# A change to a kernel

A Trainium2 kernel in raw Bass. Each change is traced through the code before it is run; then its result is given, and at the end why.

## The inputs

From the reference program:

~~~python
D_MODEL = 1024
BATCH = 1
SEQ = 512
DEPTH = 2
GRID_W = 64
CTX_LEN = 256
MLA_HEADS = 8
QK_NOPE = 64
QK_ROPE = 32
V_HEAD = 64
Q_LORA = 384
KV_LORA = 256
AXIS_ROPE = QK_ROPE // 2
ROPE_BASE = 10000.0
Q_BLOCK = 128
FNET_GROUPS = 4
FNET_GROUP_W = 64
FNET_W = FNET_GROUPS * FNET_GROUP_W
HYENA_W = 256
HYENA_CONV = 3
FILTER_EMB = 33
FILTER_ORDER = 64
DECAY_TARGET = 1e-2
FAST_DECAY_PCT = 0.3
SLOW_DECAY_PCT = 1.5
MLA_W = MLA_HEADS * V_HEAD
MIX_W = MLA_W + FNET_W + HYENA_W
OFF_Q = 0
OFF_KV = OFF_Q + Q_LORA
OFF_KR = OFF_KV + KV_LORA
OFF_F = OFF_KR + QK_ROPE
OFF_H = OFF_F + FNET_W
IN_W = OFF_H + 3 * HYENA_W
D_FF = 4 * D_MODEL
N_MOD = 6
EPS = 1e-6
N_MIXERS = 2
N_A_LAYERS = (DEPTH + 1) // 2
N_B_LAYERS = DEPTH // 2
HG_EXPAND = 128
HG_HEADS = D_MODEL // HG_EXPAND
HG_KDIM = HG_EXPAND
HG_VDIM = D_MODEL // HG_HEADS
HG_CHUNK = 32
ATT_HEAD_DIM = 128
ATT_HEADS = D_MODEL // ATT_HEAD_DIM
DILATED_GROUPS = ((128, 1), (512, 4), (2048, 16))
ROPE_THETA = 500000.0
def setup_inputs(seed=0):
    out = dict(first_inputs(seed))
    for name, value in second_inputs(seed + 1).items():
        if name != "x":
            out[name + "_2"] = value
    return out
def setup_inputs(seed=0):
    import zlib
    import numpy as np
    out = dict(_drawn_inputs(seed))
    spreads = {}
    factors = {'ctx': 3.389,
     'norm1_g': 2.864,
     'q_norm_g': 8.0,
     'kv_norm_g': 7.142,
     'hy_conv_b': 8.0,
     'hy_b1': 8.0,
     'hy_freq': 8.0,
     'hy_b2': 8.0}
    for name, (base, spread) in spreads.items():
        noise = np.random.default_rng([zlib.crc32(name.encode()), seed]).standard_normal(out[name].shape)
        drawn = base * np.exp(spread * noise) if base else spread * noise
        out[name] = jnp.asarray(drawn.astype(out[name].dtype))
    for name, factor in factors.items():
        out[name] = (out[name] * factor).astype(out[name].dtype)
    return out
~~~

## The kernel

This version passes the check below. Parts that the changes do not touch are left out, as marked.

~~~python
import itertools
import math
from contextlib import ExitStack, contextmanager
import numpy as np
import concourse.bass as bass
from concourse import mybir
F32 = mybir.dt.float32
F32R = mybir.dt.float32r
I32 = mybir.dt.int32
ALU = mybir.AluOpType
ACT = mybir.ActivationFunctionType
AX = mybir.AxisListType.X
P = 128
D = 1024
KD = D // P
LX, LC = 512, 256
T = LX + LC
X_COLS, C_COLS = (0, LX), (LX, T)
DEPTH = 2
EPS = 1e-6
HEADS, NOPE, ROPE, VDIM = 8, 64, 32, 64
QK = NOPE + ROPE
# ... lines 23 to 48 left out
    def __init__(self, nc, name, step=1):
        self.sem = nc.alloc_semaphore(name)
        self.step, self.start, self.sent = step, 0, 0
        self.turn = None
# ... lines 53 to 56 left out
    def at(self, n):
        value = (self.start + n) * self.step
        return value if self.turn is None else value + self.turn[0] * (self.turn[1] * self.step)
# ... lines 60 to 65 left out
class Signals:
# ... lines 67 to 92 left out
        self.landed = signal("landed", "tables_landed", 16)
# ... lines 94 to 116 left out
    def landing(self, name):
        return self.called(name, 16)
# ... lines 119 to 131 left out
    def stage(self, nc, own=False):
        before = list(self.named)
# ... lines 134 to 141 left out
    def loop(self, nc, n, **per_turn):
        before = {s: s.start for s in self.all()}
# ... lines 144 to 157 left out
    def __init__(self, ctx, nc, name, shape):
        self.hi = ctx.enter_context(nc.sbuf_tensor(name + "_hi", shape, F32R))
        self.lo = ctx.enter_context(nc.sbuf_tensor(name + "_lo", shape, F32R))
        self.parts = (self.hi, self.lo)
class SplitAt:
    def __init__(self, nc, name, shape, at):
        size = 4 * shape[1] * shape[2]
        self.hi = nc.alloc_sbuf_tensor_at(name + "_hi", shape, F32R, offset=at)
        self.lo = nc.alloc_sbuf_tensor_at(name + "_lo", shape, F32R, offset=at + size)
        self.parts = (self.hi, self.lo)
class Side:
    def __init__(self, w, s, c0, n, bias):
        self.w, self.s, self.c0, self.n, self.bias = w, s, c0, n, bias
class Unit:
    def __init__(self, src, kt, n, jobs):
        self.src, self.kt, self.n, self.jobs = src, kt, n, jobs
    def place(self, slot):
        return slot[:, 0:self.kt * self.n].rearrange("p (k n) -> p k n", k=self.kt)
    def pieces(self, slot):
        if not isinstance(self.src, tuple):
            return [(self.place(slot), self.src)]
        to = self.place(slot).rearrange("p k (s n) -> p s k n", s=2)
        return [(to[:, s], src) for s, src in enumerate(self.src)]
class Job:
    def __init__(self, w, a, acts, kt, m, n, engine, evac, kind="keep", hidden=None, dst=None, needs=(),
                 after=(), weights_first=True, square=None, where=None, make=None, taken=None, unit=None,
                 ready=None):
        self.where = where
        self.unit, self.ready = unit, ready or {}
        self.make, self.taken = make, taken
        self.w, self.a, self.acts, self.kt, self.m, self.n = w, a, acts, kt, m, n
        self.engine, self.evac, self.kind, self.hidden, self.dst = engine, evac, kind, hidden, dst
        self.needs, self.after, self.weights_first = needs, after, weights_first
        self.square, self.wide, self.sums, self.by_pool, self.slow = square, None, None, False, False
def cut(w, r0, r1, c0, n=UNIT, jobs=()):
    src = w[r0:r1, bass.ds(c0, n)].rearrange("(k p) n -> p k n", p=P)
# ... lines 194 to 197 left out
    for at in itertools.chain((BEFORE,), main):
# ... lines 199 to 213 left out
    def gpsimd(self, pool):
        yield from ()
class Region:
    def __init__(self, S, M, slots, banks):
        self.S, self.M, self.slots, self.banks = S, M, slots, banks
        self.jobs, self.units, self.sides, self.taken = [], [], [], {}
        self.landed, self.loaded = [0] * RING, M.loaded
        M.loaded = 0
        self.held, self.slot_turn = {}, -1
        self.group_of = {}
        self.count = {"act": 0, "dve": 0}
        self.halved, self.n_wide, self.n_sums, self.last_sums = {}, 0, 0, None
        self.n_split = self.n_square = self.turn = self.norms = self.norm_batches = self.posts = self.blocks_split = 0
# ... lines 227 to 263 left out
        self.banks, self.turn = banks, 0
# ... lines 265 to 274 left out
    def wait_done(self, eng, j):
        done = self.S.by_act if j.engine == "act" else self.S.by_dve
        eng.wait_ge(done.sem, done.at(j.nth))
    def sync(self, sp):
        S, M = self.S, self.M
# ... lines 280 to 287 left out
    def products(self, pe, j, k0, k1, base, share, cols=None, ready=None):
        S, M = self.S, self.M
# ... lines 290 to 339 left out
        S = self.S
# ... lines 341 to 352 left out
        S = self.S
# ... lines 354 to 368 left out
        S, M = self.S, self.M
# ... lines 370 to 381 left out
        S, M, unit = self.S, self.M, self.units[u]
        landed = S.weights[u % RING]
# ... lines 384 to 388 left out
        S, M = self.S, self.M
# ... lines 390 to 438 left out
        S, M, unit = self.S, self.M, self.units[u]
# ... lines 440 to 443 left out
        S, M = self.S, self.M
# ... lines 445 to 481 left out
    def emit(self, nc, ahead=()):
        self.M.loaded = len(ahead)
        with self.S.stage(nc) as block:
            @block.sync
            def _(sp):
                weave(self.sync(sp), [s.sync(sp) for s in self.sides])
                for u, unit in enumerate(ahead):
                    sp.wait_ge(self.S.w_lo.sem, self.S.w_lo.at(len(self.units)))
                    for to, src in unit.pieces(self.M.ring[:, u, :]):
                        sp.dma_start(to, src).then_inc(*self.S.weights[u].one)
# ... lines 492 to 503 left out
class NormThread(Thread):
    SUM_BANK = 7
    def __init__(self, R, src, a, b, width, scale, bias, split, start, squares, limit, gains=0, lag=1):
        self.S, self.M, self.src, self.a, self.b, self.width = R.S, R.M, src, a, b, width
        self.scale, self.bias, self.split, self.start, self.squares = scale, bias, split, start, squares
        self.limit, self.gains, self.lag = limit, gains, lag
        self.kk = 1024 // (b - a)
        self.n_batches = KD // self.kk
        self.first, self.batch0 = R.norms, R.norm_batches
        R.norms += 1
        R.norm_batches += self.n_batches if split else 0
        R.sides.append(self)
    def needs(self):
        return {i * self.kk: [(self.S["norm_lo"], self.batch0 + i + 1)] for i in range(self.n_batches)}
    def at(self, step):
        return self.start + min(self.lag + step, self.limit)
# ... lines 520 to 526 left out
        S, M, n = self.S, self.M, self.first
# ... lines 528 to 535 left out
        M, a, b = self.M, self.a, self.b
# ... lines 537 to 542 left out
        S = self.S
# ... lines 544 to 547 left out
    def high_parts(self, act, step, pace=0.5):
        S, a, b = self.S, self.a, self.b
        for i in range(self.n_batches):
# ... lines 551 to 561 left out
            act.activation(self.split.hi[:, ks, a:b], scr, ACT.Copy).then_inc(*S["norm_hi"].one)
    def product(self, dve, i):
        S, a, b = self.S, self.a, self.b
# ... lines 565 to 569 left out
        S = self.S
# ... lines 571 to 574 left out
        S, a, b = self.S, self.a, self.b
# ... lines 576 to 595 left out
    def __init__(self, R, sides, residual_at, *args):
        self.sides, self.wides, self.residual_at = sides, R.n_wide, residual_at
        super().__init__(R, *args)
# ... lines 599 to 601 left out
        S, M, n, a, b = self.S, self.M, self.first, self.a, self.b
# ... lines 603 to 616 left out
        S, M, a, b = self.S, self.M, self.a, self.b
# ... lines 618 to 634 left out
        S, M, a, b = self.S, self.M, self.a, self.b
# ... lines 636 to 652 left out
    def __init__(self, R, y, last, *args):
        self.y, self.last, self.sums = y, last, R.n_sums
        self.post = R.posts
        R.posts += 1
        super().__init__(R, *args)
# ... lines 658 to 660 left out
        S, M, n, a, b = self.S, self.M, self.post, self.a, self.b
# ... lines 662 to 675 left out
        S, M, n = self.S, self.M, self.post
# ... lines 677 to 689 left out
        S, M, n, a, b = self.S, self.M, self.post, self.a, self.b
# ... lines 691 to 702 left out
        S, M, n, a, b = self.S, self.M, self.post, self.a, self.b
# ... lines 704 to 711 left out
        S = self.S
# ... lines 713 to 715 left out
        S, n = self.S, self.post
# ... lines 717 to 735 left out
class LeaveThread(Thread):
    def __init__(self, R, B, dst, border, half, start):
        self.R, self.S, self.M, self.tok, self.dst, self.border, self.start = R, R.S, R.M, B.tokens, dst, border, start
        self.half = half
        self.items = [(2 * half + t, kh) for t in range(2) for kh in range(2)]
        self.banks = (0, 1, 2, 3) if half else (6,) * 4
        self.former = [R.taken[b] for b in self.banks] if half else []
        self.n0 = 4 * half
        R.sides.append(self)
    def engine(self, i):
        return "act" if i % 2 else "dve"
    def kept(self, eng, n):
# ... lines 748 to 751 left out
        S, M = self.S, self.M
        for i, ((t, kh), bank) in enumerate(zip(self.items, self.banks)):
# ... lines 754 to 764 left out
        S, M = self.S, self.M
# ... lines 766 to 768 left out
    def scalar(self, act):
        for i in (1, 3):
            yield self.start + i // 2
            to, src = self.keep(act, i)
            act.activation(to, src, ACT.Copy).then_inc(*self.S["left_by_act"].one)
    def vector(self, dve):
        for i in (0, 2):
            yield self.start + i // 2
            to, src = self.keep(dve, i)
            dve.tensor_copy(to, src).then_inc(*self.S["left_by_dve"].one)
    def sync(self, sp):
        S = self.S
# ... lines 781 to 787 left out
class SplitThread(Thread):
    def __init__(self, R, blocks, split, lo, hi, start, made=()):
        self.made = made
        self.S, self.blocks, self.split, self.lo, self.hi, self.start = R.S, blocks, split, lo, hi, start
        self.first = R.blocks_split
        R.blocks_split += len(blocks)
        R.sides.append(self)
    def needs(self):
        return {k: [(self.S["block_lo"], self.first + n + 1)] for n, (k, _) in enumerate(self.blocks)}
    def scalar(self, act):
# ... lines 798 to 800 left out
        for k, block in self.blocks:
            act.activation(self.split.hi[:, k, self.lo:self.hi], block, ACT.Copy).then_inc(*self.S["block_hi"].one)
    def vector(self, dve):
        S = self.S
# ... lines 805 to 809 left out
class SideThread(Thread):
    TURN_BANKS = (6, 5)
    WIDE = 512
    def __init__(self, R, plan, sw, sa, start, pitch, gains, lag=2, free=()):
        self.S, self.M, self.plan, self.sw, self.sa = R.S, R.M, plan, sw, sa
        self.gains, self.lag, self.free = gains, lag, free
        self.times, self.done = [start], [0]
        for side, _ in plan:
            self.times.append(self.times[-1] + pitch[side.n - 1])
            self.done.append(self.done[-1] + (KD - 1) * side.n)
        self.quiet = []
        R.sides += [self, SideStore(self)]
    def at(self, u, k):
        at = self.times[u] + (self.times[u + 1] - self.times[u]) * k / KD
        for a, b in self.quiet:
            at += b - a if at > a else 0
        return at
# ... lines 827 to 830 left out
    def sync(self, sp):
        S, n = self.S, 4 * len(self.plan)
        for i in range(n):
# ... lines 834 to 841 left out
            elif i >= 2:
                sp.wait_ge(S.side_step.sem, S.side_step.at(self.done[former] + (2 * r + 2) * self.plan[former][0].n))
# ... lines 844 to 847 left out
        S, M = self.S, self.M
# ... lines 849 to 860 left out
    def vector(self, dve):
        S, M = self.S, self.M
        for u, (side, _) in enumerate(self.plan):
            for k in range(KD):
# ... lines 865 to 871 left out
                for c in range(side.n):
# ... lines 873 to 877 left out
                    else:
                        dve.wait_ge(S.side_step.sem, S.side_step.at(self.done[u] + (k - 1) * side.n + c + 1))
# ... lines 880 to 884 left out
    def __init__(self, side):
        self.side = side
    def vector(self, dve):
        S, M, sides = self.side.S, self.side.M, self.side
# ... lines 889 to 915 left out
def norm(nc, S, M, src, kt, width, groups, out, scale, bias=None, split=None, k0=0, add=None, summed=None):
# ... lines 917 to 919 left out
    with S.stage(nc) as block:
        @block.scalar
        def _(act):
# ... lines 923 to 934 left out
            for k in range(kt if add is None else 0):
# ... lines 936 to 943 left out
                if split:
                    act.wait_ge(S.scaled.sem, S.scaled.at(k + 1))
                    act.activation(split.hi[:, k0 + k, lo:hi], M.f[:, k % 2, 0:w], ACT.Copy).then_inc(*S.hi.one)
# ... lines 947 to 999 left out
def px_cut(io, l, c0, jobs=()):
# ... lines 1001 to 1034 left out
def run_braided(nc, S, threads):
    with S.stage(nc, own=True) as block:
# ... lines 1037 to 1043 left out
        def _(act):
            braid([t.scalar(act) for t in threads])
        @block.vector
        def _(dve):
            braid([t.vector(dve) for t in threads])
        @block.gpsimd
        def _(pool):
            braid([t.gpsimd(pool) for t in threads])
class BankOwners:
    def __init__(self, M):
        self.M, self.owner = M, {}
    def claim(self, pe, bank, *freed):
        for sig, n in self.owner.pop(bank, ()):
            pe.wait_ge(sig.sem, sig.at(n))
        self.owner[bank] = freed
class MixerBuffers:
    def __init__(self, nc, S, M, io, l, base):
        self.nc, self.S, self.M, self.io, self.l = nc, S, M, io, l
        self.banks = BankOwners(M)
        self.last = l == DEPTH - 1
# ... lines 1064 to 1073 stand in the diff
        self.swap = sb("mx_swap", [P, P], 93)
        self.conv = sb("mx_conv", [P, 2, LX], 93.5)
        self.turned = sb("mx_roped", [P, LX], 97.5)
        self.chan = sb("mx_chan", [P, 2 * P], 88)
        self.probs = [M.sq[:, :, :].rearrange("p a n -> p (a n)").rearrange("p (k q) -> p k q", k=6),
                      sb("mx_probs", [P, 6, 2 * P], 80)]
        self.m = sb("mx_m", [P, 2, HY], 86)
        self.flat = M.ps[:, :, :].rearrange("p a b -> p (a b)")
    def tables(self, side, nt):
        def sb(name, shape, kb):
# ... lines 1084 to 1089 stand in the diff
        self.t_in, self.t_ch, self.t_tok, self.before = t_in, t_ch, t_tok, before
        self.tok = sb("mx_tok", [P, self.nt, 2, length], 64)
        self.ab = sb("mx_ab", [P, self.nt, 2, 2, P], 80)
        self.ch0 = before.ch0 + before.nt if before else 0
        self.f0 = before.f0 + 2 if before else 0
        self.landed = 1 + (before is not None)
    def sync(self, sp):
        X, S = self.X, self.X.S
        yield self.t_in
        if not self.before:
            sp.dma_start(X.chan[:, :], X.io["fnet_channels"]).then_inc(*S.landing("channels_landed").one)
        else:
            sp.wait_ge(S["fourier_acc"].sem, S["fourier_acc"].at(self.f0))
        sp.dma_start(self.tok[:, :, :, :], X.io[f"fnet_tokens_{self.length}"])\
            .then_inc(*S.landing("token_tables_landed").one)
    def tensor(self, pe):
        X, S, M, nt, lo = self.X, self.X.S, self.X.M, self.nt, self.lo
        yield self.t_ch
        if not self.before:
            pe.wait_ge(S.landing("channels_landed").sem, S.landing("channels_landed").at(1))
# ... lines 1110 to 1116 left out
        for f in range(2):
# ... lines 1118 to 1128 left out
            mm.then_inc(*S["fourier_acc"].one)
    def vector(self, dve):
        S, M = self.X.S, self.X.M
        yield self.t_ch + 0.5
        if self.before:
            dve.wait_ge(S["fourier_acc"].sem, S["fourier_acc"].at(self.f0))
# ... lines 1135 to 1138 left out
    def scalar(self, act):
        S, M = self.X.S, self.X.M
        for f in range(2):
            yield self.t_tok[f] + 1
            act.wait_ge(S["fourier_acc"].sem, S["fourier_acc"].at(self.f0 + f + 1))
            act.activation(M.p[:, 6 + f, self.lo:self.lo + self.length], M.ps[:, self.banks[f], 0:self.length],
                           ACT.Copy).then_inc(*S["fourier_out"].one)
class LatentThread(Thread):
    def __init__(self, X, t_kv, t_q):
        self.X, self.t_kv, self.t_q = X, t_kv, t_q
        groups = [X_COLS] if X.last else [X_COLS, C_COLS]
        M = X.M
        self.parts = [(3, 2, KV_LORA, [X_COLS, C_COLS], lambda i: M.f[:, i, :], (4, 5), M.rs[:, :], "kv_norm_g"),
                      (0, 3, Q_LORA, groups, lambda i: X.q_squares[:, i, :], (6, 7), M.sq[:, 0, :], "q_norm_g")]
    def scalar(self, act):
        X, S, M = self.X, self.X.S, self.X.M
        yield 0.1
        for k0, n, _, groups, squares, _, _, _ in self.parts:
            w = groups[-1][1]
            for i in range(n):
                act.activation(squares(i)[:, 0:w], M.p[:, k0 + i, 0:w], ACT.Square).then_inc(*S["latent_sq"].one)
        yield self.t_kv + 0.5
        act.preload_act_table_set("natural_log")
        for part, (_, _, width, groups, _, banks, rs, _) in enumerate(self.parts):
# ... lines 1163 to 1170 left out
    def tensor(self, pe):
        X, S, M = self.X, self.X.S, self.X.M
        done = 0
        for part, (_, n, _, groups, squares, banks, _, _) in enumerate(self.parts):
# ... lines 1175 to 1177 left out
            for i in range(n):
                done += 1
                pe.wait_ge(S["latent_sq"].sem, S["latent_sq"].at(done))
# ... lines 1181 to 1184 left out
    def vector(self, dve):
        X, S, M = self.X, self.X.S, self.X.M
        for part, (k0, n, _, groups, _, _, rs, gain) in enumerate(self.parts):
# ... lines 1188 to 1190 left out
            for i in range(n):
                c = M.p[:, k0 + i, 0:w]
                dve.scalar_tensor_tensor(c, c, M.col(gain, X.l, i), rs[:, 0:w], ALU.mult, ALU.mult)\
                    .then_inc(*S["latent"].one)
class ValueThread(Thread):
    BANKS = (2, 3, 4, 5)
    def __init__(self, X, t_in, start):
        self.X, self.t_in, self.start = X, t_in, start
# ... lines 1199 to 1217 stand in the diff
        X, S, M = self.X, self.X.S, self.X.M
        for t in range(T // P):
            yield self.start + 1.8 * (t + 1)
            act.wait_ge(S["values_acc"].sem, S["values_acc"].at(t + 1))
            act.activation(X.v[:, t, :], M.ps[:, self.BANKS[t % 4], :], ACT.Copy).then_inc(*S["values_kept"].one)
class KeyRopeThread(Thread):
    BANK = 6
    def __init__(self, X, t_in, start):
        self.X, self.t_in, self.start = X, t_in, start
    def sync(self, sp):
        X, S = self.X, self.X.S
        yield self.t_in
        landed = S.landing("rope_landed")
        tables = X.io["rope_tables"]
        sp.dma_start(X.swap[:, :], X.io["rope_swap"]).then_inc(*landed.one)
        sp.dma_start(X.rope[NOPE:QK, :, :], tables[NOPE:QK]).then_inc(*landed.one)
        sp.dma_start(X.rope[QK:P, 1, :], tables[NOPE:QK, 1]).then_inc(*landed.one)
    def tensor(self, pe):
        X, S, M = self.X, self.X.S, self.X.M
        yield self.start
        landed = S.landing("rope_landed")
        pe.wait_ge(landed.sem, landed.at(3))
        X.banks.claim(pe, self.BANK, (S["key_rope_part"], 1))
        pe.matmul(M.ps[0:QK, self.BANK, :], X.swap[0:QK, 0:QK], M.p[0:QK, 5, 0:LX], start=True, stop=True)\
            .then_inc(*S["key_swapped"].one)
    def vector(self, dve):
        X, S, M = self.X, self.X.S, self.X.M
        yield self.start + 0.5
        r = slice(NOPE, QK)
        landed = S.landing("rope_landed")
        dve.wait_ge(landed.sem, landed.at(3))
        dve.wait_ge(S["key_swapped"].sem, S["key_swapped"].at(1))
        dve.tensor_tensor(X.turned[r, :], M.ps[r, self.BANK, :], X.rope[r, 1, :], ALU.mult)\
            .then_inc(*S["key_rope_part"].one)
# ... lines 1252 to 1313 stand in the diff
        X, S, M, h = self.X, self.X.S, self.X.M, self.head
        bank, q = self.banks[0], X.q[h % 2]
        scale = 1.0 / math.sqrt(QK)
# ... lines 1317 to 1323 stand in the diff
            dve.wait_ge(S["key_roped"].sem, S["key_roped"].at(4))
        part = S["head_rope_part"]
        dve.scalar_tensor_tensor(X.turned[r, :], M.ps[s, bank, :], scale, X.rope[s, 1, :], ALU.mult, ALU.mult)\
# ... lines 1327 to 1330 left out
        dve.tensor_tensor(q[r, 0:LX], q[r, 0:LX], X.turned[r, :], ALU.add).then_inc(*S["head_roped"].one)
class QueryWeights(Thread):
    def __init__(self, X, t_in):
        self.X, self.t_in = X, t_in
    def sync(self, sp):
        X, S = self.X, self.X.S
        yield self.t_in
        for k in range(3):
            src = X.io["w_uq"][X.l][k * P:(k + 1) * P, :].rearrange("p (h n) -> p h n", n=QK)
            sp.dma_start(X.wq[:, k, :, 0:QK], src).then_inc(*S.landing("w_uq_landed").one)
    def gpsimd(self, pool):
        X, S = self.X, self.X.S
        yield self.t_in + 1
        landed = S.landing("w_uq_landed")
# ... lines 1345 to 1347 left out
        for half in range(2):
            to, src = slice(8 * half, 8 * half + 8), slice(8 - 8 * half, 16 - 8 * half)
            o = pool.tensor_copy(halves(QK)[:, :, :, to], halves(NOPE)[:, :, :, src])
        o.then_inc(*S["w_uq_swapped"].one)
class AttendThread(Thread):
    S_BANK, T_BANK, Y_BANK = 0, 3, 5
    def __init__(self, X, start, width):
        self.X, self.start, self.width = X, start, width
        self.units = []
        for h in range(HEADS):
            self.units += [(h, i * 2 * P, 0, T) for i in range(2)] + ([] if X.last else [(h, LX, LX, LC)])
    def at(self, u, inside):
        return self.start + u * self.width + inside
# ... lines 1361 to 1363 left out
    def tensor(self, pe):
        X, S, M, units = self.X, self.X.S, self.X.M, self.units
        t_ps = X.flat[:, self.T_BANK * 512:self.T_BANK * 512 + T]
        def scores(u):
            h, q0, k0, w = units[u]
            if u == 0:
                for bank in (0, 1, 2):
                    X.banks.claim(pe, bank)
                pe.wait_ge(S["key_roped"].sem, S["key_roped"].at(4))
# ... lines 1373 to 1377 left out
            for i in range(2):
                a = 0
                while a < w:
                    at = i * w + a
                    n = min(w - a, 512 - at % 512)
                    mm = pe.matmul(X.flat[:, at:at + n], X.q[h % 2][0:QK, q0 + i * P:q0 + (i + 1) * P],
                                   X.k[h % 2][0:QK, k0 + a:k0 + a + n], start=True, stop=True)
                    a += n
            mm.then_inc(*S.scores.one)
        def turn(u, i):
            w = units[u][3]
            n = 2 * u + i
            pe.wait_ge(S.probs.sem, S.probs.at(n + 1))
            if n:
                pe.wait_ge(S.probs_t.sem, S.probs_t.at(n))
            else:
                for bank in (3, 4):
                    X.banks.claim(pe, bank)
# ... lines 1396 to 1398 left out
        def values(u):
            h, _, k0, w = units[u]
# ... lines 1401 to 1403 left out
            else:
                X.banks.claim(pe, self.Y_BANK)
                pe.wait_ge(S["values_kept"].sem, S["values_kept"].at(T // P))
            for j in range(w // P):
                mm = pe.matmul(M.ps[0:VDIM, self.Y_BANK, 0:2 * P], X.v[:, k0 // P + j, h * VDIM:(h + 1) * VDIM],
# ... lines 1409 to 1420 left out
    def scalar(self, act):
        X, S, M, units = self.X, self.X.S, self.X.M, self.units
        t_ps = X.flat[:, self.T_BANK * 512:self.T_BANK * 512 + T]
        def keep(u, i):
# ... lines 1425 to 1428 left out
            if i == 0 and u == 1:
                act.wait_ge(S["fourier_acc"].sem, S["fourier_acc"].at(2 if X.last else 4))
            act.activation(X.probs[u % 2][:, 0:w // P, i * P:(i + 1) * P],
                           t_ps[:, 0:w].rearrange("p (k q) -> p k q", q=P), ACT.Copy).then_inc(*S.probs_t.one)
# ... lines 1433 to 1452 left out
    def vector(self, dve):
        X, S, M, units = self.X, self.X.S, self.X.M, self.units
# ... lines 1455 to 1468 left out
        def store(u):
# ... lines 1470 to 1472 left out
            if h >= 4 and u % X.per_head == 0 and h % 2 == 0:
                dve.wait_ge(S["hyena_out"].sem, S["hyena_out"].at(2 if X.last else 4))
# ... lines 1475 to 1488 left out
class HyenaThread(Thread):
    def __init__(self, X, sb, lo, length, t_in, t_conv, t_z, t_f, t_b, before=None):
        self.X, self.lo, self.length, self.nt, self.before = X, lo, length, length // P, before
# ... lines 1492 to 1506 left out
    def sync(self, sp):
        X, S = self.X, self.X.S
# ... lines 1509 to 1511 left out
        landed = S.landing("hyena_tables_landed")
# ... lines 1513 to 1515 left out
        sp.wait_ge(S["fourier_acc"].sem, S["fourier_acc"].at(2 if X.last else 4))
        if self.before:
            sp.wait_ge(S["hyena_mixed"].sem, S["hyena_mixed"].at(self.f0))
        sp.dma_start(self.kf[:, :, :, :], X.filters[X.l, self.length]).then_inc(*S.landing("hyena_kf_landed").one)
    def tensor(self, pe):
        X, S, M, nt, length = self.X, self.X.S, self.X.M, self.nt, self.length
# ... lines 1522 to 1529 left out
        for f in range(nt):
            yield self.t_f[f]
            bank = 6 + f % 2
            if f == 0:
                landed = S.landing("hyena_tables_landed")
                pe.wait_ge(landed.sem, landed.at(4 if self.before else 2))
# ... lines 1536 to 1555 left out
        S, M = self.X.S, self.X.M
# ... lines 1557 to 1565 left out
        X, S, M, n = self.X, self.X.S, self.X.M, self.length
# ... lines 1567 to 1573 left out
    def vector(self, dve):
        X, S, M = self.X, self.X.S, self.X.M
# ... lines 1576 to 1583 left out
        dve.wait_ge(S["fourier_acc"].sem, S["fourier_acc"].at(2 if X.last else 4))
# ... lines 1585 to 1592 left out
        for f in range(self.nt):
            yield self.t_f[f] + 3.5
            if f == 0:
                landed = S.landing("hyena_kf_landed")
                dve.wait_ge(landed.sem, landed.at(2 if self.before else 1))
                dve.wait_ge(S["fourier_acc"].sem, S["fourier_acc"].at(2 if X.last else 4))
# ... lines 1599 to 1604 left out
            k0, k1 = self.kf[:, f, 0, :], self.kf[:, f, 1, :]
# ... lines 1606 to 1627 left out
class AheadThread(Thread):
    def __init__(self, X, units, start, after=None):
        self.X, self.units, self.start, self.after = X, units, start, after
    def sync(self, sp):
        X = self.X
# ... lines 1633 to 1635 left out
        for u, unit in enumerate(self.units):
            for to, src in unit.pieces(X.M.ring[:, u, :]):
                sp.dma_start(to, src).then_inc(*X.S.weights[u].one)
        X.M.loaded = len(self.units)
def mixers(nc, S, M, io, l):
    with ExitStack() as ctx:
        base = (nc.sbuf_base + 31) // 32 * 32
        ctx.enter_context(nc.sbuf_tensor(f"mixer_slab{l}", [P, int(MIX_KB * 256)], F32))
        X = MixerBuffers(nc, S, M, io, l, base)
        X.base, X.heads, X.filters = base, [], M.filters
        both = not X.last
        T0, W = (54.0, 11.0) if both else (46.0, 10.5)
        fill = lambda u, inside=0: T0 + u * W + 6.7 + inside
        tables = X.tables("x", LX // P)
        fx = FourierThread(X, tables, 0, LX, (0, 1, 2, 3), 0, 0, (10.5, 17.4))
# ... lines 1651 to 1657 stand in the diff
                             [fill(7), fill(8)])
            some = X.tables("c", LC // P)
            fc = FourierThread(X, some, LX, LC, (6, 7), 17.5, 48.5, (50.5, 52), fx)
            hc = HyenaThread(X, some, LX, LC, (fill(9), fill(9, 1)), 28, fill(10), [fill(11), fill(11, 1.7)],
                             [fill(13), fill(13, 1.7)], hx)
            threads += [hx, fc, hc]
        else:
            threads.append(HyenaThread(X, tables, 0, LX, (3, 18), 13, fill(0),
                                       [fill(1), fill(1, 3.4), fill(3), fill(3, 3.4)], [fill(5), fill(7)]))
        threads.append(AheadThread(X, square_cuts(io["w_out"][l])[:2], 60))
        run_braided(nc, S, threads)
# ... lines 1669 to 1682 left out
        M.y = self.at("second_y", [P, KD, LX], 112)
        scr = self.at("second_scr", [P, 2, 1024], 128)
        M.scr = [scr[:, i, :] for i in range(2)]
        M.resets = self.at("resets", [P, LX], 136)
        M.causal = self.at("causal", [P, P], 138)
        self.rot_params = self.at("rot_params", [ROT, 2], 138.5)
        M.eps_ones = self.at("eps_ones", [P, P], 139)
        M.entry_gain = self.at("entry_gain", [P, KD], 139.5)
        M.total = self.at("total_squares", [P, LX], 140)
        M.sums = self.at("sums", [P, 3, LX], 142)
# ... lines 1693 to 1696 left out
    def at(self, name, shape, n, dtype=F32):
        return self.nc.alloc_sbuf_tensor_at(name, shape, dtype, offset=self.kb(n))
SIDES_IN, SIDES_LATE = range(4, 10), range(10, 12)
SIDE_PITCH = 5.4, 5.2
def first_layer(nc, S, M, io, l, B=None):
    last = l == DEPTH - 1
# ... lines 1703 to 1751 left out
    with ExitStack() as ctx:
# ... lines 1753 to 1766 left out
        else:
            sw = ctx.enter_context(nc.sbuf_tensor("side_w0", [P, 2, 2, wide], F32))
            more = ctx.enter_context(nc.sbuf_tensor("side_a0", [P, 2, wide], F32))
# ... lines 1770 to 1857 left out
class RotaryTableThread(Thread):
    def __init__(self, R, B, io, start, free):
        self.S, self.M, self.B, self.io, self.start, self.free = R.S, R.M, B, io, start, free
        R.sides.append(self)
    def sync(self, sp):
# ... lines 1863 to 1866 left out
        sp.dma_start(B.positions[:, :], io["positions_2"].to_broadcast([ROT, LX])).then_inc(*S.landing("positions_landed").one)
        sp.dma_start(B.rot_params[:, :], io["rot_params"]).then_inc(*S.landing("positions_landed").one)
        sp.dma_start(M.resets[:, :], io["chunk_resets"]).then_inc(*S.landing("chunk_tables_landed").one)
        sp.dma_start(M.causal[:, :], io["chunk_causal"]).then_inc(*S.landing("chunk_tables_landed").one)
# ... lines 1871 to 1901 left out
class RecurrenceThread(Thread):
    N_CHUNKS = LX // CHUNK
    def __init__(self, R, B, n, jobs, mix, tail):
        self.R, self.S, self.M, self.B, self.n, self.jobs, self.mix, self.tail = R, R.S, R.M, B, n, jobs, mix, tail
        self.former = [R.taken[b] for b in range(3, BANKS) if n == 0 and b in R.taken]
        self.norms = R.norms
        R.sides.append(self)
# ... lines 1909 to 1965 left out
    def high_part(self, act, n):
        S, B = self.S, self.B
        act.wait_ge(S["rec_y"].sem, S["rec_y"].at(n + 1))
        act.activation(self.mix.hi[:, n, :], B.rn, ACT.Copy).then_inc(*S["rec_hi"].one)
    def sigmoid(self, act, i, to):
# ... lines 1971 to 1974 left out
        act.activation(to, self.M.ps[:, j.bank, :], ACT.Sigmoid).then_inc(*S["rec_sig"].one)
    def scalar(self, act):
# ... lines 1977 to 1996 left out
        act.activation(B.ket, M.ps[:, 3, :], ACT.Copy).then_inc(*S["rec_ket"].one)
# ... lines 1998 to 2072 left out
    def __init__(self, nc, M, at):
        names = ("sg", "kk", "b", "eb", "nb", "ke", "qs", "gs")
        made = [nc.alloc_sbuf_tensor_at("r_" + n, [P, LX], F32, offset=at + 2048 * i) for i, n in enumerate(names)]
        self.sg, self.kk, self.b, self.eb, self.nb, self.ke, self.qs, self.gs = (m[:, :] for m in made)
        self.st = nc.alloc_sbuf_tensor_at("r_st", [P, LX // CHUNK, P], F32, offset=at + 2048 * len(names))
        f, sq = (t[:, :, :].rearrange("p a b -> p (a b)") for t in (M.f, M.sq))
        self.sqs, self.rn, self.vf = (f[:, i * LX:(i + 1) * LX] for i in range(3))
        self.at, self.ket, self.v = (sq[:, i * LX:(i + 1) * LX] for i in range(3))
# ... lines 2081 to 2110 left out
class DilatedThread(Thread):
    STEPS, ITEMS = 6, 4
    def __init__(self, R, B, n, ends, k_jobs, following):
        self.R, self.S, self.M, self.B, self.n, self.ends, self.k_jobs = R, R.S, R.M, B, n, ends, k_jobs
        self.following = following
        self.s_ps = R.M.ps[:, 3:5, :].rearrange("p a b -> p (a b)")[:, 0:T]
        self.t_ps = R.M.ps[:, 5:7, :].rearrange("p a b -> p (a b)")[:, 0:T]
        self.y_ps = R.M.ps[:, 7, :]
        self.former = [R.taken[b] for b in range(3, BANKS) if n == 0 and b in R.taken]
        R.sides.append(self)
    def at(self, u, inside=0):
        ends = self.following if self.following else [self.ends[-1]] * self.STEPS
        return ends[u] + (0 if self.following else inside)
# ... lines 2124 to 2172 left out
    def scalar(self, act):
        S, M, base = self.S, self.M, self.n * self.ITEMS
        for u in range(self.ITEMS + 1):
            yield self.at(u)
            if u >= 1:
                i = u - 1
                act.wait_ge(S.turned.sem, S.turned.at(base + i + 1))
                act.activation(M.sq[:, i % 2, :], self.t_ps, ACT.Copy).then_inc(*S.probs_t.one)
# ... lines 2181 to 2213 left out
    def __init__(self, attended):
        self.attended = attended
# ... lines 2216 to 2220 left out
    def __init__(self, attended):
        self.attended = attended
# ... lines 2223 to 2239 left out
    def __init__(self, R, dst, src, start):
        self.R, self.dst, self.src, self.start, self.batches = R, dst, src, start, R.norm_batches
        R.sides.append(self)
# ... lines 2243 to 2248 left out
    def __init__(self, nc, at, v_at, mask_at):
        def sb(name, shape, offset):
            return nc.alloc_sbuf_tensor_at("d_" + name, shape, F32, offset=offset)
        size = 2 * GROUPS2 * LX * 4
        self.qk = [sb(f"qk{b}", [P, 2 * GROUPS2, LX], at + b * size) for b in range(2)]
        self.vf = sb("vf", [P, 2, LX], at + 2 * size)
        self.swp = sb("swp", [ROT, 2, LX], at + 2 * size + 4096)
        self.v = [sb(f"v{b}", [P, GROUPS2, 4, P], v_at + b * 6144) for b in range(2)]
        self.masks = sb("masks", [P, 4 * LX + 2 * P], mask_at)
def dilated(R, io, h, B, normed):
# ... lines 2259 to 2308 left out
    last = []
# ... lines 2310 to 2322 left out
def second_network(nc, S, M, io, R, B, entered):
# ... lines 2324 to 2368 left out
    def ffn(l, normed):
# ... lines 2370 to 2424 left out
        threads = []
# ... lines 2426 to 2454 left out
class Memory:
    def __init__(self, nc, ctx):
        def sb(name, shape, dt=F32):
            return ctx.enter_context(nc.sbuf_tensor(name, shape, dt))
# ... lines 2459 to 2507 left out
    def gpsimd(self, pool):
        S, M = self.X.S, self.X.M
        yield -3
        pool.memset(self.rows[:, :, :], 0.0).then_inc(*S["rows_cleared"].one)
        pool.memset(M.ones[:, :], 1.0)
        pool.memset(M.eps[:, :], EPS)
        pool.memset(M.eps_squared[:, :], EPS * EPS)
        pool.memset(M.nmax[:, :], 0.0).then_inc(*S["constants"].one)
# ... lines 2516 to 2558 left out
    def __init__(self, X, rows, start, pitch, n):
        self.X, self.rows, self.start, self.pitch, self.n = X, rows, start, pitch, n
    def at(self, u):
        return self.start + u * self.pitch
# ... lines 2563 to 2622 left out
    def __init__(self, X, start):
        self.X, self.start = X, start
# ... lines 2625 to 2643 left out
    def __init__(self, X, lb, start):
        self.X, self.lb, self.start = X, lb, start
# ... lines 2646 to 2665 left out
    def __init__(self, X, start, pitch):
        self.X, self.start, self.pitch = X, start, pitch
        M = X.M
        self.tok = [t[:, :, :].rearrange("p a n -> p (a n)")[:, 0:D] for t in (M.f, M.sq)]
# ... lines 2670 to 2714 left out
    def __init__(self, nc, ctx, S, io, length):
        nt = length // P
        self.length, self.nt, self.io, self.S = length, nt, io, S
        sb = lambda name, shape: ctx.enter_context(nc.sbuf_tensor(f"{name}{length}", shape, F32))
        self.emb, self.decay = sb("emb", [EMB, length]), sb("decay", [P, nt, 2 * HY])
        self.tk = sb("tk", [P, nt, 2, length // 2])
        self.emb_landed, self.landed = S.landing(f"filter_emb_{length}"), S.landing(f"filter_tables_{length}")
# ... lines 2722 to 2858 left out
    def __init__(self, S, M, io):
        self.S, self.M, self.io, self.banks = S, M, io, BankOwners(M)
class StoredThread(Thread):
    def __init__(self, X, at, n):
        self.X, self.at, self.n = X, at, n
# ... lines 2864 to 2981 left out
~~~

## The check

Each version is built for the chip and then run in the instruction-level simulator with its race detector on. The run must end, and the outputs must be finite and agree with the reference within bounds. A version can fail by a data race, a semaphore race, a deadlock, NaN or inf, wrong values, a read of memory that it has not written, or a refusal by the build. The simulator fills memory that was never written with NaN and refuses most reads of bytes that still belong to an earlier tile. The race detector takes semaphore waits and drains, with what follows from them, as order. Queue order serves between TensorE's matmuls and transposes, except in the row-tile case below; on another engine it does not order a compute instruction's write after an earlier compute instruction's read, whatever the distance. It also counts as data races, when nothing orders them, two engines on one PSUM bank and 32-partition quadrant, reads included; two matmuls from different row tiles of one tiling mode into one bank and quadrant; and two Pool instructions in which different Q7 cores both read or both write the same 16 partitions, the cores being counted from each operand's start partition. A wait on an engine's compute instruction covers its earlier compute instructions. Most reads of SBUF or PSUM bytes last written under another tensor's name are refused, padding included.

## Change 1, to the kernel above

~~~diff
--- before.py
+++ after.py
@@ -1064,10 +1064,11 @@
         self.per_head = 2 if self.last else 3
         def sb(name, shape, kb):
             return nc.alloc_sbuf_tensor_at(f"{name}{l}", shape, F32, offset=base + int(1024 * kb))
-        self.wkv = sb("mx_wkv", [P, 2, HEADS, P], 0)
+        self.wkv = sb("mx_wkv", [P, 2, 2, HEADS * NOPE], 0)
         self.wq = sb("mx_wq", [P, 3, HEADS, P], 8)
         self.q = [sb(f"mx_q{b}_", [P, T], 20 + 6 * b) for b in range(2)]
         self.k = [sb(f"mx_k{b}_", [P, T], 23 + 6 * b) for b in range(2)]
+        self.k.append(nc.alloc_sbuf_tensor_at(f"mx_k2_{l}", [P, T], F32, offset=M.slab + THIRD_KEY))
         self.v = sb("mx_v", [P, T // P, HEADS * VDIM], 32)
         self.q_squares = sb("mx_qsq", [P, 3, T], 32)
         self.rope = sb("mx_rope", [P, 2, LX], 89)
@@ -1084,6 +1085,7 @@
             return self.nc.alloc_sbuf_tensor_at(f"{name}{self.l}{side}", shape, F32, offset=self.base + int(1024 * kb))
         return sb
 MIX_KB = 99.5
+THIRD_KEY = 44 * 1024
 class FourierThread(Thread):
     def __init__(self, X, sb, lo, length, banks, t_in, t_ch, t_tok, before=None):
         self.X, self.lo, self.length, self.nt, self.banks = X, lo, length, length // P, banks
@@ -1199,19 +1201,22 @@
     def sync(self, sp):
         X, S = self.X, self.X.S
         yield self.t_in
-        src = X.io["w_ukv"][X.l].rearrange("(k p) (h n) -> p k h n", p=P, n=P)
-        sp.dma_start(X.wkv[:, :, :, :], src).then_inc(*S.landing("w_ukv_landed").one)
+        for k in range(2):
+            src = X.io["w_ukv"][X.l][k * P:(k + 1) * P, :].rearrange("p (h s n) -> p h s n", s=2, n=NOPE)
+            for s in range(2):
+                to = X.wkv[:, k, s, :].rearrange("p (h n) -> p h n", n=NOPE)
+                sp.dma_start(to, src[:, :, s, :]).then_inc(*S.landing("w_ukv_landed").one)
     def tensor(self, pe):
         X, S, M = self.X, self.X.S, self.X.M
         yield self.start
         landed = S.landing("w_ukv_landed")
-        pe.wait_ge(landed.sem, landed.at(1))
+        pe.wait_ge(landed.sem, landed.at(4))
         pe.wait_ge(S["latent"].sem, S["latent"].at(2))
         for t in range(T // P):
             bank = self.BANKS[t % 4]
             X.banks.claim(pe, bank, (S["values_kept"], t + 1))
             for k in range(2):
-                mm = pe.matmul(M.ps[:, bank, :], M.p[:, 3 + k, t * P:(t + 1) * P], X.wkv[:, k, :, NOPE:P],
+                mm = pe.matmul(M.ps[:, bank, :], M.p[:, 3 + k, t * P:(t + 1) * P], X.wkv[:, k, 1, :],
                                start=k == 0, stop=k == 1)
             mm.then_inc(*S["values_acc"].one)
     def scalar(self, act):
@@ -1252,62 +1257,88 @@
         key = M.p[r, 5, 0:LX]
         dve.tensor_tensor(key, key, X.rope[r, 0, :], ALU.mult).then_inc(*S["key_rope_part"].one)
         dve.wait_ge(S["key_rope_part"].sem, S["key_rope_part"].at(2))
-        for k in X.k:
+        for k in X.k[:2]:
             dve.tensor_tensor(k[r, 0:LX], key, X.turned[r, :], ALU.add).then_inc(*S["key_roped"].one)
             dve.tensor_copy(k[r, LX:T], M.p[r, 5, LX:T]).then_inc(*S["key_roped"].one)
+class ThirdKeyThread(Thread):
+    def __init__(self, X, start):
+        self.X, self.start = X, start
+    def gpsimd(self, pool):
+        X, S = self.X, self.X.S
+        r = slice(NOPE, QK)
+        yield self.start
+        pool.wait_ge(S["w_uq_swapped"].sem, S["w_uq_swapped"].at(1))
+        pool.wait_ge(S["key_roped"].sem, S["key_roped"].at(2))
+        pool.wait_ge(S["fourier_acc"].sem, S["fourier_acc"].at(2))
+        pool.tensor_copy(X.k[2][r, :], X.k[0][r, :]).then_inc(*S["third_key_roped"].one)
 class HeadThread(Thread):
     def __init__(self, X, head, start, banks):
         self.X, self.head, self.start, self.banks = X, head, start, banks
-        self.n_act = 3 if X.last else 4
+        self.keys = head % 2 == 0
+        kept, accs = ((5, 1) if X.last else (6, 2)), ((3, 1) if X.last else (3, 2))
+        before = lambda n: head // 2 * sum(n) + head % 2 * n[0]
+        self.kept, self.n_kept = before(kept), kept[head % 2]
+        self.accs = before(accs)
         X.heads.append(self)
     def needs(self):
         S, h = self.X.S, self.head
-        return [(S["head_kept"], self.n_act * (h + 1)), (S["head_roped"], h + 1)]
+        more = [(S["third_key_roped"], 1)] if h == 2 else []
+        return [(S["head_kept"], self.kept + self.n_kept), (S["head_roped"], h + 1)] + more
     def freed(self, eng):
         X = self.X
         if self.head >= 2:
             eng.wait_ge(X.S.scores.sem, X.S.scores.at(X.per_head * (self.head - 1)))
+    def key_part(self, pe, bank, a, b):
+        X, M, h = self.X, self.X.M, self.head
+        for k in range(2):
+            mm = pe.matmul(M.ps[:, bank, 0:b - a], X.wkv[:, k, 0, h * NOPE:(h + 2) * NOPE], M.p[:, 3 + k, a:b], start=k == 0,
+                           stop=k == 1)
+        return mm
     def tensor(self, pe):
         X, S, M, h = self.X, self.X.S, self.X.M, self.head
         a, b, c = self.banks
-        done = self.n_act * h
         yield self.start
         if h == 0:
             pe.wait_ge(S["latent"].sem, S["latent"].at(5))
             pe.wait_ge(S["w_uq_swapped"].sem, S["w_uq_swapped"].at(1))
-        X.banks.claim(pe, a, (S["head_kept"], done + 1), (S["head_rope_part"], 2 * h + 2))
+        X.banks.claim(pe, a, (S["head_kept"], self.kept + 1), (S["head_rope_part"], 2 * h + 2))
         for k in range(3):
             mm = pe.matmul(M.ps[:, a, :], X.wq[:, k, h, :], M.p[:, k, 0:LX], start=k == 0, stop=k == 2)
         mm.then_inc(*S["head_acc"].one)
-        X.banks.claim(pe, b, (S["head_kept"], done + 2))
-        for k in range(2):
-            mm = pe.matmul(M.ps[0:NOPE, b, :], X.wkv[:, k, h, 0:NOPE], M.p[:, 3 + k, 0:LX], start=k == 0, stop=k == 1)
-        mm.then_inc(*S["head_acc"].one)
-        X.banks.claim(pe, c, (S["head_kept"], done + self.n_act))
-        for k in range(2):
-            mm = pe.matmul(M.ps[0:NOPE, c, 0:LC], X.wkv[:, k, h, 0:NOPE], M.p[:, 3 + k, LX:T], start=k == 0,
-                           stop=k == 1)
+        if self.keys:
+            X.banks.claim(pe, b, (S["head_kept"], self.kept + 3))
+            self.key_part(pe, b, 0, LX).then_inc(*S["head_acc"].one)
+        if self.keys or not X.last:
+            X.banks.claim(pe, c, (S["head_kept"], self.kept + self.n_kept))
+        if self.keys:
+            mm = self.key_part(pe, c, LX, T)
         if not X.last:
             for k in range(3):
                 mm = pe.matmul(M.ps[0:QK, c, LC:2 * LC], X.wq[:, k, h, 0:QK], M.p[:, k, LX:T], start=k == 0,
                                stop=k == 2)
-        mm.then_inc(*S["head_acc"].one)
+        if self.keys or not X.last:
+            mm.then_inc(*S["head_acc"].one)
     def scalar(self, act):
         X, S, M, h = self.X, self.X.S, self.X.M, self.head
         a, b, c = self.banks
-        q, k = X.q[h % 2], X.k[h % 2]
+        q, keys = X.q[h % 2], [X.k[h % 3], X.k[(h + 1) % 3]]
         kept = S["head_kept"]
         scale = 1.0 / math.sqrt(QK)
         yield self.start + 2.7
         self.freed(act)
-        act.wait_ge(S["head_acc"].sem, S["head_acc"].at(3 * h + 1))
+        act.wait_ge(S["head_acc"].sem, S["head_acc"].at(self.accs + 1))
         act.activation(q[0:NOPE, 0:LX], M.ps[0:NOPE, a, :], ACT.Copy, scale=scale).then_inc(*kept.one)
-        yield self.start + 4.5
-        act.wait_ge(S["head_acc"].sem, S["head_acc"].at(3 * h + 2))
-        act.activation(k[0:NOPE, 0:LX], M.ps[0:NOPE, b, :], ACT.Copy).then_inc(*kept.one)
-        yield self.start + 6.5
-        act.wait_ge(S["head_acc"].sem, S["head_acc"].at(3 * h + 3))
-        act.activation(k[0:NOPE, LX:T], M.ps[0:NOPE, c, 0:LC], ACT.Copy).then_inc(*kept.one)
+        if self.keys:
+            yield self.start + 4.5
+            act.wait_ge(S["head_acc"].sem, S["head_acc"].at(self.accs + 2))
+            for n, k in enumerate(keys):
+                act.activation(k[0:NOPE, 0:LX], M.ps[n * NOPE:(n + 1) * NOPE, b, :], ACT.Copy).then_inc(*kept.one)
+        yield self.start + (6.5 if self.keys else 4.5)
+        if self.keys or not X.last:
+            act.wait_ge(S["head_acc"].sem, S["head_acc"].at(self.accs + (3 if self.keys else 2)))
+        if self.keys:
+            for n, k in enumerate(keys):
+                act.activation(k[0:NOPE, LX:T], M.ps[n * NOPE:(n + 1) * NOPE, c, 0:LC], ACT.Copy).then_inc(*kept.one)
         if not X.last:
             act.activation(q[0:QK, LX:T], M.ps[0:QK, c, LC:2 * LC], ACT.Copy, scale=scale).then_inc(*kept.one)
     def vector(self, dve):
@@ -1317,7 +1348,7 @@
         r, s = slice(NOPE, QK), slice(QK, P)
         yield self.start + 2.7
         self.freed(dve)
-        dve.wait_ge(S["head_acc"].sem, S["head_acc"].at(3 * h + 1))
+        dve.wait_ge(S["head_acc"].sem, S["head_acc"].at(self.accs + 1))
         if h:
             dve.wait_ge(S["head_roped"].sem, S["head_roped"].at(h))
         else:
@@ -1651,7 +1682,8 @@
         threads = [fx, ValueThread(X, 1, 24.3), QueryWeights(X, 2), KeyRopeThread(X, 1.5, 34.6), LatentThread(X, 4, 6.6)]
         starts = [35.5, 42] + [fill(X.per_head * (j - 1)) for j in range(2, HEADS)]
         for j, at in enumerate(starts):
-            threads.append(HeadThread(X, j, at, (3, 4, 5) if j == 0 else (6, 7, 6)))
+            threads.append(HeadThread(X, j, at, (3, 4, 5) if j == 0 else ((6, 7, 6) if j % 2 == 0 else (6, 7, 7))))
+        threads.append(ThirdKeyThread(X, 40))
         threads.append(AttendThread(X, T0, W))
         if both:
             hx = HyenaThread(X, tables, 0, LX, (3, 18), 13, fill(0), [fill(u) for u in (1, 2, 4, 5)],
~~~

### Trace

1. The diff, hunk by hunk.
 - MixerBuffers: `wkv` goes from [P,2,8,128] to [P,2,2,512]. `X.k` gains `k[2]`, [P,768] F32 at `M.slab + 44*1024`.
 - `THIRD_KEY` constant.
 - ValueThread: four DMAs instead of one, wait 1 → 4, value operand `wkv[:, k, 1, :]`.
 - KeyRopeThread loops over `X.k[:2]`. New ThirdKeyThread on Pool, signal `third_key_roped`.
 - HeadThread: keys made in pairs by even heads, new counts for `head_kept` and `head_acc`, destinations `X.k[h % 3]` and `X.k[(h + 1) % 3]`.
 - HeadThread.vector: wait now at `self.accs + 1`.
 - mixers: odd heads use banks (6,7,7). ThirdKeyThread is added at 40.

2. `wkv` size. Old 2·8·128·4 = 8192 bytes, new 2·2·512·4 = 8192 bytes, so `wq` at 8 KiB stays clear. Each DMA writes 8 runs of 64 into `wkv[:, k, s, :]`. Four DMAs on one landing signal give 4·16, and `landed.at(4)` asks for the full sum. Columns for head h are h·64..h·64+63 in both s halves. The value operand is contiguous with 512 columns in the same (h, n) order as before. Head tensors run after the `latent` wait and after ValueThread on the same PE queue (24.3 before 35.5), so PE has already waited for these bytes. Closed.

3. Paired product. `wkv[:, k, 0, h*64:(h+2)*64]` is 128 columns: head h lands on PSUM partitions 0–63 and head h+1 on 64–127. The last even head is 6, giving columns 384..511, in bounds. ACT copies partitions `n*64:(n+1)*64` to rows 0–63, start partitions 0 and 64, fp32. Each k pair has start and stop in its own group. In bank c the query group of 256 columns starts after the key group has stopped, so clearing bits loses nothing. Closed.

4. `head_kept` counts. Not last: an even head makes q, two from b, two from c and the context q = 6. An odd head makes q and context q = 3; but `kept = (6, 2)` says 2. Counting again: an odd head performs `q[0:NOPE, 0:LX]` and `q[0:QK, LX:T]`, which is 2, so the constant agrees. Last layer: 1+2+2 = 5 even, 1 odd, which agrees. For head 2, `before` gives 8 or 6. For head 3 it gives 14 or 11. `head_acc`: even 3, odd 2 or 1, which agrees with `accs`. Bank b is released at kept+3 (q, then two copies), right. Bank c is released at the last copy.

5. Banks. For odd heads c = 7. Head 1 claims 6 and, if not last, 7. Head 2 claims 6, then 7, then 6 again, which waits for its own q copy and rope parts. ACT makes that q copy before waiting for accs+2, and DVE needs only accs+1. No cycle. In the last layer an odd head makes no c matmul and does not claim. Closed.

6. `k[2]` contents. Rows 0–63 come from head 2 (n=0), rows 64–95 from the Pool copy of `k[0]`, after `key_roped` reaches 2, which covers both column ranges of `k[0]`. Pool touches SBUF only, the same partitions on both sides. `head % 2 == 0` heads write `k[h%3]` and `k[(h+1)%3]`: head 0 → k0,k1; head 2 → k2,k0; head 4 → k1,k2; head 6 → k0,k1. What else lives at slab + 44 KiB is in lines left out.

7. Who reads the keys? The AttendThread scores line stands outside every hunk: `X.k[h % 2][0:QK, k0 + a:k0 + a + n]`. Is the parity index still the right one?
 - Head 0: reads k0, which holds head 0. Right.
 - Head 1: reads k1, which holds head 1, written by head 0's thread. Right.
 - Head 2: reads k0. Its keys were put in k2, and k0 received `n = 1`, head 3's keys. Wrong.
 - Head 3: reads k1, which holds head 1's keys, or head 4's once written. Its own are in k0. Wrong.
 - Head 4: reads k0, still head 3's, or head 6's later. Wrong; its own are in k1.
 - Head 5: reads k1, holding head 4's. Wrong.
 - Head 6: reads k0, right. Head 7: reads k1, right.
 The `head_kept` need of head 2 is met only after the copy into k0, so head 2 surely scores its queries against head 3's keys. `k[2]` is never read at all. All values are finite and initialised, rope rows included, so neither NaN nor a refused read arises here.

8. Does the stale index also make a race? `freed` for head 4 waits for scores of `per_head*3` units, heads 0 to 2. Head 3 reads k1 under the stale index while ACT writes k1 for head 4, at start + 4.5 and + 6.5, which is at(u+1) + 0.2 to 2.7 for u head 3's first unit. Two things, among others, could order them: ACT's exponentials wait for each unit's scores, and PE's later scores wait for ACT work. S banks 0–2 are filled by one unit (2·768 columns = 1536), so each unit's scores must follow the previous unit's softmax. Whether ACT reaches the exponential of the neighbouring unit before the key copy depends on yields in lines left out (1409 to 1420 and 1433 to 1452). The same question stands for head 6 against head 5 on k1. The race is possible, not shown. Head 2's write to k0 waits for all of head 0's scores, and head 1 reads k1, so that pair is ordered.

9. Size of the error. Four heads of eight attend with another head's keys, in both layers, for image queries and, in layer 0, context queries. The softmax weights then belong to unrelated scores, and the 512 MLA channels are half of the mixer output. `kv_norm_g` and `q_norm_g` are scaled by 7.142 and 8, so scores are large and the weights sharp; the difference should not be small.

10. Weighing. The certain fault on every schedule is the unchanged `X.k[h % 2]` against destinations modulo 3, giving finite but wrong attention. A race on k1 between head 3's scores and head 4's key copy is possible and would be reported earlier, but its order hangs on yields not printed. The forecast is wrong values, with a data race as the main alternative.

Verdict before the run: it gives wrong values (chance of passing: 3 in 100).

### Result

The version failed with a data race.

~~~text
RaceCondition: Single-core race (core 0)
READ(mx_k1_0_1995) without proper synchronization with prior op WRITE(mx_k1_0_1995) which is Activation instruction #191, but this READ is only synchronized with Activation instructions through #190.
Prior Instruction I-3095 : ACT Activation wait:S[head_acc]>=12 out=[dt.float32@mx_k1_0_1995_set:[[768, 64], [1, 512]]] in=[dt.float32@ps_set+3584:[[4096, 64], [1, 512]], 0, 1, 0] func=ActivationFunctionType.Copy  update:S[head_kept]++1
Current Instruction I-2489 :  PE Matmult wait:S[exp_ready]>=20 out=[dt.float32@ps_set:[[4096, 128], [1, 512]]] in=[dt.float32@mx_k1_0_1995_set:[[768, 96], [1, 512]], dt.float32@mx_q1_0_1993_set+256:[[768, 96], [1, 128]]] start_tensor_calc=True stop_tensor_calc=True tile_size=(128, 128) tile_position=(0, 0) 
~~~

## Trying a fix

Steps 7 and 8 found this: `mx_k1`, written by the Activation behind `head_acc` >= 12 (head 4: `accs` 10, plus 2), is read with `mx_q1` at +256, head 3's second unit. The read must follow the writers' index: `X.k[h % 3]` in `scores`.

~~~diff
--- before.py
+++ after.py
@@ -1413,5 +1413,5 @@
                     n = min(w - a, 512 - at % 512)
                     mm = pe.matmul(X.flat[:, at:at + n], X.q[h % 2][0:QK, q0 + i * P:q0 + (i + 1) * P],
-                                   X.k[h % 2][0:QK, k0 + a:k0 + a + n], start=True, stop=True)
+                                   X.k[h % 3][0:QK, k0 + a:k0 + a + n], start=True, stop=True)
                     a += n
             mm.then_inc(*S.scores.one)
~~~

With modulo 3, heads 0 to 7 read buffers 0, 1, 2, 0, 1, 2, 0, 1, as written. Heads 2, 4 and 6 overwrite buffers last read by heads at most 0, 2 and 4, exactly what `freed` waits for. The new risk is `k[2]`, now read for the first time: its slab bytes may have another occupant in left-out lines. The printed waits make a pass likely. Chance of passing: 88 in 100.

The patched version passed the check.

The pass confirms the modulo 3 read together with the whole change, including the bytes behind `k[2]`, for which the forecast had leaned on left-out lines; the patched version was not run on a chip. The patch cures the fault: every head now reads the buffer that holds its own keys. It adds no wait and gives up no part of the change, and no second printed reader uses the old index.

## Why change 1 failed

The deciding rule, from the check and the message, is that a write and a read of the same bytes on different engines need an order from semaphore waits or drains, or from what follows from them. Before the change, head h wrote and read `X.k[h % 2]`, and `freed` waited for the scores of head h - 2, that buffer's last reader. On a chip, the Trainium skill's architecture page calls unsynchronized access to one memory a real hazard, and the attention would be wrong anyway.

The trace in hindsight. Step 7 found the cause. Step 8 named the exact pair but left it as "The race is possible, not shown", and step 10 ranked wrong values above it.

Step 8 assumed that softmax traffic might order the pair. The printed lines argued otherwise: `X.S.scores.at(X.per_head * (self.head - 1))` releases head 4 after unit 8, head 3's units are 9 to 11, and `needs` for head 3 stops short of head 4's copies. In layer 0 the first copy's place, `fill(9)` + 4.5 = T0 + 10W + 0.2, falls at the start of unit 10. Softmax order would have had to separate that copy from that unit's reads, with no wait made for it. The detector also stops the run before any output is compared, so wrong values, though certain, come second.

Step 4 first counted 3 for an odd head and corrected itself to 2 at once. Step 7 said that head 4, reading k0, might find "head 6's later"; that is false, since head 6's `freed` waits for the scores of heads 0 to 4 before it writes k0. Head 4's keys were wrong all the same, being head 3's. Step 7 also gave head 5 only head 4's keys in k1; head 6's thread may write head 7's keys there while head 5 still reads, since its `freed` waits only for the scores of heads 0 to 4. The patched version has neither the race on k1 nor the wrong keys.

To carry over. When the length of a buffer rotation changes, check every reader's index against the writer's, and recheck each release wait for the head that a stale index makes read the buffer. If the reader and the write are on different engines and no wait or drain, nor what follows from them, orders the two, expect a race to be reported before the wrong values.
